# A change to a kernel

A Trainium2 kernel in Tile. Each change is traced through the code before it is run; then its result is given, and at the end why.

## The inputs

From the reference program:

~~~python
D_MODEL = 2048
BATCH = 1
SEQ = 256
DEPTH = 1
A_HEADS = 4
A_DK = 256
A_DV = 512
B_HEADS = 16
B_DK = 128
B_DV = 128
CONV_K = 5
CHUNK = 64
N_BRANCH = 2
D_FF = -(-8 * D_MODEL // (3 * 256)) * 256
EPS = 1e-6
ADA_SCALE = 0.5
A_QK = A_HEADS * A_DK
A_V = A_HEADS * A_DV
B_QKV = 2 * B_HEADS * B_DK + B_HEADS * B_DV
B_V = B_HEADS * B_DV
IN_SIZES = (
    A_QK,
    A_QK,
    A_V,
    A_V,
    2 * A_HEADS,
    2 * A_HEADS,
    B_QKV,
    B_V,
    2 * B_HEADS,
    2 * B_HEADS,
    N_BRANCH * D_MODEL,
)
IN_SPLITS = tuple(int(s) for s in np.cumsum(IN_SIZES)[:-1])
D_IN = int(sum(IN_SIZES))
kernel_name = 'hybrid_mlstm_gdn_bidir_block'
_drawn_inputs = setup_inputs
def setup_inputs(seed: int = 0) -> dict:
    key = jax.random.key(seed)
    ks = jax.random.split(key, 24)
    f32 = jnp.float32
    nrm = lambda k, shape, s: jax.random.normal(k, shape, f32) * s
    gain = lambda k, shape: 1.0 + 0.02 * jax.random.normal(k, shape, f32)
    dt = jnp.exp(jax.random.uniform(ks[10], (DEPTH, 2, B_HEADS), f32, np.log(1e-3), np.log(1e-1)))
    return {
        'x': nrm(ks[0], (BATCH, SEQ, D_MODEL), 1.0),
        'c': nrm(ks[1], (BATCH, D_MODEL), 1.0),
        'ada_w': nrm(ks[2], (DEPTH, D_MODEL, 6 * D_MODEL), ADA_SCALE * D_MODEL ** -0.5),
        'ada_b': nrm(ks[3], (DEPTH, 6 * D_MODEL), 0.02),
        'norm_mix_w': gain(ks[4], (DEPTH, D_MODEL)),
        'w_in': nrm(ks[5], (DEPTH, D_MODEL, D_IN), D_MODEL ** -0.5),
        'mlstm_b_i': nrm(ks[6], (DEPTH, 2, A_HEADS), 0.1),
        'mlstm_b_f': jnp.linspace(3.0, 6.0, A_HEADS, dtype=f32) + nrm(ks[7], (DEPTH, 2, A_HEADS), 0.1),
        'mlstm_norm_w': gain(ks[8], (DEPTH, A_V)),
        'gdn_conv_w': nrm(ks[9], (DEPTH, CONV_K, B_QKV), CONV_K ** -0.5),
        'gdn_A_log': jnp.log(jax.random.uniform(ks[11], (DEPTH, 2, B_HEADS), f32, 1.0, 16.0)),
        'gdn_dt_bias': dt + jnp.log(-jnp.expm1(-dt)),
        'gdn_norm_w': gain(ks[12], (DEPTH, B_V)),
        'w_branch_a': nrm(ks[13], (DEPTH, A_V, D_MODEL), A_V ** -0.5),
        'w_branch_b': nrm(ks[14], (DEPTH, B_V, D_MODEL), B_V ** -0.5),
        'w_out': nrm(ks[15], (DEPTH, D_MODEL, D_MODEL), D_MODEL ** -0.5),
        'norm_ffn_w': gain(ks[16], (DEPTH, D_MODEL)),
        'w_gate_up': nrm(ks[17], (DEPTH, D_MODEL, 2 * D_FF), D_MODEL ** -0.5),
        'w_down': nrm(ks[18], (DEPTH, D_FF, D_MODEL), D_FF ** -0.5),
        'norm_final_w': gain(ks[19], (D_MODEL,)),
    }
def setup_inputs(seed=0):
    import zlib
    import numpy as np
    out = dict(_drawn_inputs(seed))
    spreads = {}
    factors = {'norm_mix_w': 8.0,
     'mlstm_b_i': 8.0,
     'mlstm_norm_w': 8.0,
     'gdn_A_log': 3.093,
     'gdn_norm_w': 8.0,
     'norm_ffn_w': 8.0,
     'norm_final_w': 2.913}
    for name, (base, spread) in spreads.items():
        noise = np.random.default_rng([zlib.crc32(name.encode()), seed]).standard_normal(out[name].shape)
        drawn = base * np.exp(spread * noise) if base else spread * noise
        out[name] = __import__('jax').numpy.asarray(drawn.astype(out[name].dtype))
    for name, factor in factors.items():
        out[name] = (out[name] * factor).astype(out[name].dtype)
    return out
~~~

## The kernel

This version passes the check below. Parts that the changes do not touch are left out, as marked.

~~~python
from contextlib import ExitStack
import numpy as np
import concourse.bass as bass
import concourse.tile as tile
from concourse import mybir
from concourse._compat import with_exitstack
F32 = mybir.dt.float32
F32R = mybir.dt.float32r
AF = mybir.ActivationFunctionType
ALU = mybir.AluOpType
PSUM = bass.MemoryType.PSUM
P = 128
T = 256
D = 2048
KB = D // P
EPS = 1e-6
NH_A, DK_A, DV_A = 4, 256, 512
NH_B, DK_B = 16, 128
FF = 5632
FB = FF // P
KD = 11
GRP = 4
N0 = 4 + 3 * GRP
PK_ADAB = 0
PK_NMIX = 96
PK_NFFN = 112
PK_MNW = 128
PK_GNW = 144
PK_CONV = 160
PK_GB = 400
PK_ALOG = 401
PK_N = 402
CS_D = 0
CS_ID = 128
CS_SGN = 384
CS_OWN = 385
CS_NEXT = 389
CS_HALF = 393
CS_EVEN = 395
CS_ODD = 396
CS_N = 397
@with_exitstack
def hybrid_block(ctx: ExitStack, tc: tile.TileContext, xr, nfr, crow, pk_d, cst_d, ada2, ada4, win0, winb, wint, wba, wbb, wo, wgu, wd, out, dbg=None):
    nc = tc.nc
    V, S, G, PE = nc.vector, nc.scalar, nc.gpsimd, nc.tensor
    def pool(stack, name, bufs=1, **kw):
        return stack.enter_context(tc.tile_pool(name=name, bufs=bufs, **kw))
    cp = pool(ctx, "cp")
    st = pool(ctx, "st")
# ... lines 50 to 53 left out
    crp = pool(ctx, "crp")
    bigA = pool(sa, "bigA", 2, side="right")
    def big(p, dt, name):
        return p.tile([P, KB, T], dt, tag="b16", name=name)
    def order(ins, yes=True):
        return tc.keep_in_program_order(ins) if yes else ins
    def gps(name):
        return g_ps.tile([P, 512], F32, tag="g", name=name)
    row_c = crp.tile([P, D + 2], F32, name="crow")
    pk = cp.tile([P, PK_N], F32, name="pk")
    cst = cp.tile([P, CS_N], F32, name="cst")
    cp.tile([P, 20], F32, name="edge")
    c1 = st.tile([1, D], F32, tag="raw", bufs=3, name="c1")
    S.dma_start(c1, crow.unsqueeze(0))
    S.dma_start(cst[:, CS_ID : CS_ID + P], cst_d[:, CS_ID : CS_ID + P])
    pkn = cp.tile([P, KB], F32, name="pkn")
    S.dma_start(pkn, pk_d[:, PK_NMIX : PK_NFFN])
    S.dma_start(cst[:, CS_SGN:], cst_d[:, CS_SGN:])
    ident = cst[:, CS_ID : CS_ID + P]
    sgn = cst[:, CS_SGN : CS_SGN + 1]
    ones = cp.tile([P, P], F32, name="ones")
    V.memset(ones, 1.0)
    ones1 = ones[:, 0:1]
    onesr = cp.tile([P, P], F32R, name="onesr")
    V.tensor_copy(onesr, ones)
    mods = cp.tile([P, 2, 2, KB], F32R, name="mods")
    epsc = cp.tile([P, 1], F32, name="epsc")
    V.memset(epsc, EPS)
    mod = cp.tile([P, 64], F32, name="mod")
    V.memset(row_c[:, D:], 1.0)
    def c_row(g):
        pc_ = acc_ps.tile([P, 512], F32, tag="acc", name=f"crow{g}")
        order(PE.matmul(pc_, ones[0:1], c1[:, g * 512 : (g + 1) * 512], start=True, stop=True))
        order(S.activation(row_c[:, g * 512 : (g + 1) * 512], pc_, AF.Silu))
    asked, unasked, homes = [], [], [rows_p]
    def ask():
        part, b = unasked.pop(0)
        home = homes.pop(0)
        raw = home.tile([P, D], F32, tag="ada", name=f"ada{part}_{b}")
        order(nc.sync.dma_start(raw, ada4[part - 2, b]))
        asked.append([part, b, raw, home, 0])
    def add():
        part, b, raw, home, _ = asked.pop(0)
        homes.append(home)
        c = (part - 2) * KB + b
        order(V.scalar_tensor_tensor(raw, raw, 1.0, row_c[:, :D], ALU.mult, ALU.mult, accum_out=mod[:, c : c + 1]))
        if b == KB - 1:
            c, o = slice((part - 2) * KB, (part - 1) * KB), PK_ADAB + part * KB
            V.tensor_tensor(mod[:, c], mod[:, c], pk[:, o : o + KB], ALU.add)
    def ada_parts(*parts):
        unasked.extend((part, b) for part in parts for b in range(KB))
    def raw_tile(shape, name):
        return st.tile(shape, F32, tag="raw", bufs=3, name=name)
    behind = []
    def settle(keep=0, only=None):
        now = [f for f in behind if only is None or f.__name__ == only]
        for f in now[: len(now) - keep]:
            behind.remove(f)
            f()
    count, every = [0], [0]
    owed, held = [0], [False]
    beside = [False]
    def sums(n=1):
        while n and (unasked or asked):
            if not asked:
                ask()
            add()
            n -= 1
    def pump():
        count[0] += 1
        for a in asked:
            a[-1] += 1
        if every[0] and count[0] % every[0] == 0:
            owed[0] = 1
        more = bool(unasked and every[0] and homes)
        if asked and owed[0] and asked[0][-1] > 2 and not held[0]:
            owed[0] = 0
            add()
        if more:
            ask()
    def fjob(name, src, done):
        ps = acc_ps.tile([P, 512], F32, tag="acc", name=f"acc_{name}")
# ... lines 136 to 138 left out
        for k0 in range(0, KB, 8):
            wh = st.tile([P, 8, P], F32R, tag="wh", bufs=3, name=f"wh_{name}_{k0}")
            wl = st.tile([P, 8, P], F32R, tag="wl", bufs=3, name=f"wl_{name}_{k0}")
            S.activation(wh, raw[:, k0 : k0 + 8], AF.Copy)
            settle()
            order(V.tensor_tensor(wl, raw[:, k0 : k0 + 8], wh.bitcast(F32), ALU.subtract), beside[0])
            for k in range(8):
                kk = k0 + k
                PE.matmul(o, wh[:, k], woven(hh[:, kk]), start=kk == 0, stop=False)
                PE.matmul(o, wh[:, k], woven(hl[:, kk]), start=False, stop=False)
                PE.matmul(o, wl[:, k], woven(hh[:, kk]), start=False, stop=kk == KB - 1)
            pump()
            if k0:
                done(o.rearrange("p (c h) -> p h c", h=2))
            yield True
    def woven(a, n=2):
        return a.rearrange("p (h c) -> p c h", h=n)
    def tjob(name, chunks, xh, xl, done, early=0, by_token=None, steps=1, parts=((0, slice(0, 512)), (1, slice(0, 512)))):
        raws = {}
        def halves(u, k0):
            if u not in raws:
                raws[u] = raw_tile([P, 4, 512], f"raw_{name}_{u}")
                nc.sync.dma_start(raws[u], chunks[u])
            wh = st.tile([P, 2, 512], F32R, tag="wh", bufs=3, name=f"wh_{name}_{u}_{k0}")
            wl = st.tile([P, 2, 512], F32R, tag="wl", bufs=3, name=f"wl_{name}_{u}_{k0}")
            order(S.activation(wh, raws[u][:, k0 : k0 + 2], AF.Copy), early)
            settle()
            order(V.tensor_tensor(wl, raws[u][:, k0 : k0 + 2], wh.bitcast(F32), ALU.subtract), early or beside[0])
            return wh, wl
        todo = [(u, k0) for u in range(len(chunks)) for k0 in (0, 2)]
        made = []
        for i, q in enumerate(todo[:early]):
            made.append(halves(*q))
            if steps > 1 or i == early - 1:
                yield True
        ps = [acc_ps.tile([P, 512], F32, tag="acc", name=f"acc_{name}_{t}") for t in range(2)]
        last = 4 * len(chunks) - 1
        if by_token:
            todo = todo[:-2]
        for n, (u, k0) in enumerate(todo):
            wh, wl = made.pop(0) if made else halves(u, k0)
            for k in range(2):
                kk = 4 * u + k0 + k
                for t in range(2):
                    c = slice(t * P, (t + 1) * P)
                    order(PE.matmul(ps[t], xh[:, kk, c], woven(wh[:, k]), start=kk == 0, stop=False), early and steps > 1)
                    PE.matmul(ps[t], xl[:, kk, c], woven(wh[:, k]), start=False, stop=False)
                    PE.matmul(ps[t], xh[:, kk, c], woven(wl[:, k]), start=False, stop=kk == last)
            pump()
            if k0:
                if u == len(chunks) - 1:
                    done(ps)
            yield True
            if early and steps > 1:
                if n + early < len(todo):
                    made.append(halves(*todo[n + early]))
                yield True
        if by_token:
            w = [halves(len(chunks) - 1, k0) for k0 in (0, 2)]
            by_token()
            for i, (t, part) in enumerate(parts):
                if i > 1:
                    ps.append(acc_ps.tile([P, 512], F32, tag="acc", name=f"acc_{name}_{i}"))
                c = slice(t * P, (t + 1) * P)
                o = ps[i][:, : part.stop - part.start]
                for k in range(4):
                    kk = last - 3 + k
                    wh, wl = (woven(a[:, k % 2])[:, part.start // 2 : part.stop // 2] for a in w[k // 2])
                    PE.matmul(o, xh[:, kk, c], wh, start=i == 2 and not k, stop=False)
                    PE.matmul(o, xl[:, kk, c], wh, start=False, stop=False)
                    PE.matmul(o, xh[:, kk, c], wl, start=False, stop=kk == last)
                done(t, ps[i], part)
                yield True
    def run(job):
        for _ in job:
            pass
    fills = []
    def fill(n=1):
        while n and fills:
            if next(fills[0], None):
                n -= 1
            else:
                fills.pop(0)
    def split(hi, lo, v):
        S.activation(hi, v, AF.Copy)
        V.tensor_tensor(lo, v, hi.bitcast(F32), ALU.subtract)
    bT = cp.tile([P, 2, 32], F32, name="bT")
    eT = cp.tile([P, 2, 2, 8], F32, name="eT")
    mT = cp.tile([P, 2, 2, 8], F32, name="mT")
# ... lines 228 to 238 left out
    hl = big(bigA, F32R, "hl")
    evp = pool(sa, "evp", side="right")
    fr = pool(sf, "fr", side="right")
    Dm = cst[:, CS_D : CS_D + 384]
    heads, parts = {}, {}
    npad = [0]
    NB = 6
    NP_ = 4
    pads = []
    for i in range(NP_):
        pd = fr.tile([P, T + 4], F32, name=f"pad{i}")
        G.memset(pd, 0.0)
        pads.append(pd)
    als = {}
    def decay_load(h):
        al = als[h] = fr.tile([P, 2, T + 8], F32, tag="al", bufs=2, name=f"al{h}")
        order(G.memset(al[:, :, 0:8], 0.0))
        order(G.dma_start(al[:, :, 8:], alpha_d[:, h].partition_broadcast(P)))
    def gdn_conv(h, j, ps, pin=False):
        if j == 0:
            kq = fr.tile([P, 2, T], F32, tag="kq", bufs=2, name=f"kq{h}")
            vf = fr.tile([P, T], F32, tag="vf", bufs=2, name=f"vf{h}")
            parts[h] = (kq, vf)
            if h == 1:
                decay_load(h)
        kq, vf = parts[h]
        cb = (16 + h, h, 32 + h)[j]
        w = [pk[:, PK_CONV + 5 * cb + i : PK_CONV + 5 * cb + i + 1] for i in range(5)]
        pd = pads[npad[0] % NP_]
        npad[0] += 1
        if ps is not None:
            S.activation(pd[:, 2 : T + 2].rearrange("p (h c) -> p h c", h=2), ps, AF.Copy)
        settle(1)
        cv = fr.tile([P, T], F32, tag="cv", bufs=2, name=f"cv{h}_{j}")
        S.activation(cv, pd[:, 2 : T + 2], AF.Copy, scale=w[2])
        for i in (0, 1, 3, 4):
            order(V.scalar_tensor_tensor(cv, pd[:, i : i + T], w[i], cv, ALU.mult, ALU.add), pin)
        def end():
            order(S.activation(kq[:, j] if j < 2 else vf, cv, AF.Silu))
            if ps is None:
                evict(3 * h + j + 1 + NP_)
        behind.append(end)
    szs = {}
    def keep(dst, fn, name):
        def done(ps):
            ev = evp.tile([P, 2, 512], F32, tag="ev", bufs=1, name=f"ev_{name}")
            for t in range(2):
                S.activation(ev[:, t], ps[t], fn)
            S.dma_start(dst, ev)
        return done
    def keep_f(dst, name):
        def done(ps):
            ev = evp.tile([P, T], F32, tag="evf", bufs=2, name=f"ev_{name}")
            S.activation(ev.rearrange("p (h c) -> p h c", h=2), ps, AF.Copy)
            S.dma_start(dst, ev)
        return done
    def z_job(g, early=0):
        def done(ps):
            szs[g] = evp.tile([P, 2, 512], F32, tag="sz", bufs=1, name=f"sz{g}")
            for t in range(2):
                S.activation(szs[g][:, t], ps[t], AF.Silu)
        return tjob(f"z{g}", [wint[g, u] for u in range(4)], hh, hl, done, early)
    def b_job(h, j):
        return fjob(f"b{h}_{j}", winb[3 * (h - GRP) + j], lambda ps: gdn_conv(h, j, ps))
    def a_qk(h, j):
        return fjob(f"a{h}_{j}", winb[36 + 4 * h + j], keep_f(kq_d[h][j], f"a{h}_{j}"))
    def a_vo(i, h):
        return tjob(
            f"{'vo'[i]}{h}", [wint[4 + 4 * i + h, u] for u in range(4)], hh, hl,
            keep((v_d, o_d)[i][h], (AF.Copy, AF.Sigmoid)[i], f"{'vo'[i]}{h}"),
        )
    def m_job(i, g):
        return tjob(
            f"m{'ab'[i]}{g}", [wint[12 + 4 * i + g, u] for u in range(4)], hh, hl,
            keep((ma_d, mb_d)[i][g], AF.Sigmoid, f"m{'ab'[i]}{g}"),
        )
# ... lines 315 to 317 left out
    def evict(o):
        if o <= 3 * GRP:
            S.activation(pads[(o - 1) % NP_][:, 2 : T + 2], first[o], AF.Copy)
    def gates(w0, zz, first):
# ... lines 322 to 325 left out
        u = w0.tile([P, T], F32, name="u")
        order(S.activation(u, zz, AF.Abs))
        order(S.activation(u, u, AF.Exp, scale=-1.0))
        gdn_conv(0, 0, None, True)
        yield
        ea = w0.tile([P, 1], F32, name="ea")
        order(S.activation(ea, pk[:, PK_ALOG : PK_ALOG + 1], AF.Exp))
        den = w0.tile([P, T], F32, name="gden")
# ... lines 334 to 336 left out
        tr = w0.tile([P, 2, T], F32, name="tr")
# ... lines 338 to 344 left out
        s2 = w0.tile([P, T], F32, name="s2")
        V.tensor_tensor(s2, u, u, ALU.mult)
        poly = w0.tile([P, T], F32, name="poly")
# ... lines 348 to 356 left out
        sp = w0.tile([P, T], F32, name="sp")
        V.scalar_tensor_tensor(sp, zz, 0.0, poly, ALU.max, ALU.add)
        V.tensor_scalar(sp, sp, ea, -1.0, ALU.mult, ALU.mult)
        def factors():
            order(S.activation(s2[32:64], sp[32:64], AF.Exp))
            G.dma_start(alpha_d.rearrange("d h t -> (d h) t"), s2[32:64])
            decay_load(0)
# ... lines 364 to 367 left out
        mm = w0.tile([P, 2, T + 1], F32, name="mm")
        G.memset(mm[64:72], 0.0)
        R = slice(64, 72)
        V.tensor_tensor_scan(mm[R, 0, 1:], fi[R], zz[R], 0.0, ALU.add, ALU.max)
        V.tensor_tensor_scan(mm[R, 1, 0:T][:, ::-1], fi[R, ::-1], zz[R, ::-1], 0.0, ALU.add, ALU.max)
        ex = w0.tile([P, 2, 3, T], F32, name="ex")
# ... lines 374 to 379 left out
        def weights():
            order(S.activation(ex[R], ex[R], AF.Exp))
            for v in range(2):
                r0 = 64 + 4 * v
                G.dma_start(mal_d[v], ex[r0 : r0 + 4, v, 0])
# ... lines 385 to 389 left out
        ev0 = w0.tile([P, D + 2], F32, tag="ra", bufs=5, name="ev0")
# ... lines 391 to 406 left out
    with ExitStack() as s0:
        w0 = pool(s0, "w0")
        x = w0.tile([P, KB, T], F32, name="x")
        ss = w0.tile([P, 2], F32, name="ssx")
        rows = w0.tile([P, T], F32, name="rows")
        xt = []
        for t in range(2):
            xt.append(w0.tile([P, D + 2], F32, tag="ra", bufs=5, name=f"xt{t}"))
# ... lines 415 to 421 left out
        order(S.activation(ss, ss, AF.Sqrt, bias=epsc, scale=1.0 / D))
        def spans(b):
            return (slice(0, 1024), slice(1024, D + 2)) if b == KB - 1 else (slice(0, D + 2),)
        def loads(b):
            ra = [w0.tile([P, D + 2], F32, tag="ra", bufs=5, name=f"ra{b}_{i}") for i in range(2)]
            raw = st.tile([P, N0, P], F32, tag="raw", bufs=3, name=f"raw0_{b}")
            for i in range(2):
                for c in spans(b):
                    order(nc.sync.dma_start(ra[i][:, c], ada2[b, :, i, c]))
            n = 4 if b == KB - 1 else N0
            for o in range(0, N0, n):
                order(nc.sync.dma_start(raw[:, o : o + n], win0[b, :, o : o + n]))
            return ra, raw
        def scale(b, ra):
            m2 = w0.tile([P, 2, 2], F32, tag="m2", bufs=3, name=f"m2_{b}")
            summed(b, ra[0], pkn[:, b : b + 1], m2[:, 0])
            return m2
        def summed(b, rows, f, m):
            cs = spans(b)
            for i, c in enumerate(cs):
                order(V.scalar_tensor_tensor(rows[:, c], rows[:, c], f, row_c[:, c], ALU.mult, ALU.mult, accum_out=m[:, i : i + 1]))
            if len(cs) > 1:
                order(V.tensor_tensor(m[:, 0:1], m[:, 0:1], m[:, 1:2], ALU.add))
        def spread(b):
            order(V.tensor_tensor(x[:, b], x[:, b], rows, ALU.mult))
# ... lines 447 to 449 left out
        dg = w0.tile([P, T], F32, name="dgx")
# ... lines 451 to 459 left out
        prow = acc_ps.tile([P, 512], F32, tag="acc", name="prow")
        order(PE.matmul(prow[:, :T], ones, dg, start=True, stop=True))
        order(S.activation(rows, prow[:, :T], AF.Copy))
        order(S.activation(w0.tile([P, 1], F32, name="warm"), ones1, AF.Exp))
        banks = [acc_ps.tile([P, 512], F32, tag="acc", name=f"first{i}") for i in range(4)]
        banks += [gps(f"first{i}") for i in range(4, 8)]
        first = [banks[o // 2][:, (o % 2) * T : (o % 2 + 1) * T] for o in range(N0)]
        def constants():
            for c in (slice(0, CS_ID), slice(CS_ID + P, CS_SGN)):
                nc.sync.dma_start(cst[:, c], cst_d[:, c])
# ... lines 470 to 488 left out
        wh = [st.tile([P, 8, P], F32R, tag="wh", bufs=3, name=f"wh_first{i}") for i in range(2)]
        wl = [st.tile([P, 8, P], F32R, tag="wl", bufs=3, name=f"wl_first{i}") for i in range(2)]
# ... lines 491 to 499 left out
        zz = w0.tile([P, T], F32, name="zz")
# ... lines 501 to 508 left out
        for i, _ in enumerate(opened):
# ... lines 510 to 514 left out
    ccs = [bk.tile([P, 2, 2, P], F32, name=f"cc{i}") for i in range(NB)]
    R = bk.tile([P, 2, 8, 32], F32, name="R")
    X = bk.tile([P, 2, 8, 2, 32], F32, name="X")
    UL = bk.tile([P, 2, 8, P], F32, name="UL")
# ... lines 519 to 521 left out
    def gdn_phase1(h):
# ... lines 523 to 525 left out
        dec = fr.tile([P, 2, 384], F32, tag="dec", bufs=1, name=f"dec{h}")
        def decay():
            af, ab = al[:, 0, 8:], al[:, 1, 8:]
            for o, a, m in (
                (dec[:, 0, 0:256], af, Dm[:, 128:384]),
                (dec[:, 0, 256:384], af[:, P:], ident),
                (dec[:, 1, 0:256][:, ::-1], ab[:, ::-1], Dm[:, 0:256][:, ::-1]),
                (dec[:, 1, 256:384][:, ::-1], ab[:, 0:P][:, ::-1], ident[:, ::-1]),
            ):
                order(V.tensor_tensor_scan(o, a, m, 0.0, ALU.mult, ALU.add), not h)
        if h >= 2:
            decay()
        kh = fr.tile([P, 2, T], F32R, tag="kqh", bufs=1, name=f"kqh{h}")
        kl = fr.tile([P, 2, T], F32R, tag="kql", bufs=1, name=f"kql{h}")
        S.activation(kh, kq, AF.Copy)
        V.tensor_tensor(kl, kq, kh.bitcast(F32), ALU.subtract)
        sq = fr.tile([P, 2, T], F32, tag="sqkq", bufs=1, name=f"sqkq{h}")
# ... lines 543 to 554 left out
        sm = bk.tile([P, 12], F32, tag="sm", bufs=NB + 1, name=f"sm{h}")
        r4, sig, nsg = sm[:, 0:4], sm[:, 4:8], sm[:, 8:12]
        nn = fr.tile([P, 8], F32, tag="nn", bufs=2, name=f"nn{h}")
# ... lines 558 to 565 left out
        vv = bk.tile([P, 2, P], F32, tag="vv", bufs=NB, name=f"vv{h}")
        for t in range(2):
            S.activation(vv[:, t], vps[:, t * P : (t + 1) * P], AF.Copy, scale=nn[:, t : t + 1])
        mi = fr.tile([P, 4, P], F32, tag="mi", bufs=1, name=f"mi{h}")
        mb = fr.tile([P, 2, P], F32, tag="mb", bufs=1, name=f"mb{h}")
        gg = bk.tile([P, 2, P], F32, tag="gg", bufs=NB, name=f"gg{h}")
        at = bk.tile([P, 2, 384], F32, tag="at", bufs=NB, name=f"at{h}")
# ... lines 573 to 595 left out
        if g not in uus:
            uus[g] = bk.tile([64, 32, 32], F32, tag="uu", bufs=1, name=f"uu{g}")
# ... lines 598 to 609 left out
        def corners():
            for b in range(4):
                r0, c0 = 32 * b, 32 * (b ^ 1)
                order(S.activation(cc[r0 : r0 + 32, 0, :, c0 : c0 + 32], (mb if b % 2 else mi)[r0 : r0 + 32, 0:2, c0 : c0 + 32], AF.Copy))
            for b in range(2):
                r0, c0 = 64 * b, 64 * (b ^ 1)
                order(S.activation(cc[r0 : r0 + 64, 1, :, c0 : c0 + 64], (mb if b else mi)[r0 : r0 + 64, 0:2, c0 : c0 + 64], AF.Copy))
# ... lines 617 to 619 left out
    def gdn_invert(g):
        uu = uus.pop(g)
        tmp = bk.tile([64, 256], F32, tag="utmp", bufs=1, name=f"utmp{g}")
        def store(rows):
            G.dma_start(inv_d[g][:, rows], uu[:, rows])
# ... lines 625 to 644 left out
    def gdn_blocks(g):
        cg = bk.tile([P, 2, 512], F32, tag="uu", bufs=1, name=f"cg{g}")
# ... lines 647 to 651 left out
        def mix(dst, a, ca, b, cb):
            order(V.tensor_scalar(dst, b, cb, None, ALU.mult))
            order(V.scalar_tensor_tensor(dst, a, ca, dst, ALU.mult, ALU.add))
# ... lines 655 to 670 left out
    def gdn_phase2(g, p):
# ... lines 672 to 678 left out
        pt0 = bk.tile([P, 4, P], F32, tag="pt", bufs=2, name=f"pt0_{g}_{p}")
# ... lines 680 to 690 left out
        E_ = p2[:, 0:P]
        Et = bk.tile([P, P], F32, tag="Et", bufs=1, name=f"Et{g}_{p}")
# ... lines 693 to 699 left out
        pt1 = bk.tile([P, 4, P], F32, tag="pt", bufs=2, name=f"pt1_{g}_{p}")
# ... lines 701 to 717 left out
        z = bk.tile([P, 2, 4, P], F32, tag="z", bufs=1, name=f"z{g}_{p}")
        r = bk.tile([P, 2, 2, P], F32, tag="r", bufs=1, name=f"r{g}_{p}")
        pair4 = lambda ps: ps.rearrange("p (e k c) -> p e k c", e=2, k=2)
        def apply(name, rhs, t0, t1):
            ps = pair4(gps(f"{name}_{g}_{p}"))
            for e in range(2):
                PE.matmul(ps[:, e, 0], UL4[:, 0, t0, 2 * p + e], rhs(e)[:, 0], start=True, stop=True)
                PE.matmul(ps[:, e, 1], UL4[:, 1, t1, 2 * p + e], rhs(e)[:, 1], start=True, stop=True)
            for e in range(2):
                sg3 = hd[e][5]
                S.activation(z[:, e, t0], ps[:, e, 0], AF.Copy, scale=sg3[:, t0, 0:1])
                S.activation(z[:, e, 2 + t1], ps[:, e, 1], AF.Copy, scale=sg3[:, t1, 1:2])
# ... lines 730 to 740 left out
        px = gps(f"px_{g}_{p}")
# ... lines 742 to 757 left out
        for e in range(2):
            h, hl_ = 4 * g + 2 * p + e, 2 * p + e
            obt = obp.tile([P, T], F32, tag="obt", bufs=2, name=f"obt{h}")
# ... lines 761 to 763 left out
    def gdn_norm(g, p, po2, rqs):
        ons = [bk.tile([P, 2, P], F32, tag="on", bufs=2, name=f"on{g}_{p}_{e}") for e in range(2)]
        so = bk.tile([P, 3, 2, 2], F32, tag="so", bufs=2, name=f"so{g}_{p}")
# ... lines 767 to 772 left out
        sz = szs[g]
        def scaled():
            order(S.activation(so[:, 1], so[:, 1], AF.Sqrt, bias=epsc, scale=1.0 / (DK_B * DK_B)))
            V.reciprocal(so[:, 1], so[:, 1])
            for e in range(2):
                V.scalar_tensor_tensor(so[:, 2, e], rqs[e], DK_B**-0.5, so[:, 1, e], ALU.mult, ALU.mult)
            for e, t in te:
                c = (2 * p + e) * P
                V.scalar_tensor_tensor(
                    ons[e][:, t], po2[:, (2 * e + t) * P : (2 * e + t + 1) * P], so[:, 2, e, t : t + 1], sz[:, t, c : c + P], ALU.mult, ALU.mult
                )
        behind.append(scaled)
        return ons
    def steps(*gens):
        gens = list(gens)
        while gens:
            gens = [g for g in gens if next(g, "end") != "end"]
            if gens:
                yield
    def drive(gen, n=2):
        for _ in gen:
            fill(n)
    def stream(h0):
        todo = []
        def piece():
            for q in list(todo):
                q[0] -= 1
                if not q[0]:
                    todo.remove(q)
                    next(heads1[q[1]])
# ... lines 803 to 816 left out
    def o_load(g, home):
        o4 = home.tile([P, 4, T], F32, tag="o4", bufs=2 if g else 1, name=f"o4_{g}")
        G.dma_start(o4, ob_d[g].rearrange("h p t -> p h t"))
        return o4
    def mlstm(h):
        mp, load = mq["pool"], G
        bc = mp.tile([P, 2, T], F32, tag="bc", bufs=2, name=f"bc{h}")
        for d in range(2):
            order(load.dma_start(bc[:, d], mal_d[d, h].partition_broadcast(P)), h < 2)
        kq = mp.tile([P, 4, T], F32, tag="mkq", bufs=3, name=f"mkq{h}")
        order(load.dma_start(kq, kq_d[h].rearrange("j p t -> p j t")), h < 2)
        yield
        dec = mp.tile([P, 2, 384], F32, tag="mdec", bufs=2, name=f"mdec{h}")
# ... lines 830 to 846 left out
        vt = mp.tile([P, 2, DV_A], F32, tag="mkq", bufs=3, name=f"vt{h}")
# ... lines 848 to 855 left out
        so = ml.tile([P, 2, DV_A], F32, tag="so", bufs=2, name=f"sgo{h}")
# ... lines 857 to 867 left out
        dn = ml.tile([P, 2, 2], F32, tag="dn", bufs=2, name=f"dn{h}")
# ... lines 869 to 872 left out
        hs = ml.tile([P, 2, DV_A], F32, tag="hs", bufs=2, name=f"hs{h}")
        sq = ml.tile([P, DV_A], F32, tag="sqh", bufs=2, name=f"sqh{h}")
        ss = ml.tile([P, 2], F32, tag="ssh", bufs=2, name=f"ssh{h}")
# ... lines 876 to 888 left out
        S.activation(ss, ss, AF.Sqrt, bias=epsc, scale=1.0 / DV_A)
# ... lines 890 to 906 left out
    after = (0, 1, 2, 1, 2, 2, 2, 2, 4, 0)
    last = (0, 1, 2, 1, 2, 2, 1, 1, 3, 0)
    second = (0, 2, 2, 1, 2, 2, 2, 2, 3, 0)
    for pair in ((0, 1), (2, 3)):
# ... lines 911 to 915 left out
        for n, _ in enumerate(steps(*(heads1[h] for h in pair))):
            fill(3 + n)
    ada_parts(2, 3, 4)
    def invert(g):
        gen = gdn_invert(g)
        next(gen)
        fill(4 if g else 6)
        beside[0] = g > 0
        for _ in gen:
            fill(1)
        beside[0] = False
# ... lines 927 to 969 left out
    pool(sc, "edgeC").tile([P, 56], F32, name="edgeC")
# ... lines 971 to 974 left out
    def o_split(g, o4):
        order(S.activation(obh[:, 4 * g : 4 * g + 4], o4, AF.Copy))
        order(V.tensor_tensor(obl[:, 4 * g : 4 * g + 4], o4, obh[:, 4 * g : 4 * g + 4].bitcast(F32), ALU.subtract))
    def y_b(g):
        gt = gtp.tile([P, 2, 512], F32, tag="gt", bufs=2, name=f"gtb{g}")
        def done(ps):
            for t in range(2):
                V.tensor_tensor(mg[:, t, g * 512 : (g + 1) * 512], gt[:, t], ps[t], ALU.mult)
        for n, x in enumerate(by(g, done)):
            if n == 2:
                order(nc.sync.dma_start(gt, mb_d[g]))
            yield x
    def by(g, done):
        return tjob(f"yb{g}", [wbb[g, u] for u in range(4)], obh, obl, done)
    def y_a(g):
        gt = gtp.tile([P, 2, 512], F32, tag="gt", bufs=2, name=f"gta{g}")
        nc.sync.dma_start(gt, ma_d[g])
        def done(ps):
            c = slice(g * 512, (g + 1) * 512)
            for t in range(2):
                V.tensor_tensor(gt[:, t], gt[:, t], ps[t], ALU.mult)
                V.tensor_tensor(mg[:, t, c], mg[:, t, c], gt[:, t], ALU.add)
        return tjob(f"ya{g}", [wba[g, u] for u in range(4)], hah, hal, done)
    def merged(g, mgh, mgl):
        for e2 in range(2):
            px = gps(f"pxm{g}_{e2}")
            for e in range(2):
                f = 2 * e2 + e
                for t in range(2):
                    PE.transpose(
                        px[:, e * T + t * P : e * T + (t + 1) * P], mg[:, t, g * 512 + f * P : g * 512 + (f + 1) * P], ident
                    )
            b = 4 * g + 2 * e2
            split(mgh[:, b : b + 2], mgl[:, b : b + 2], px.rearrange("p (e t) -> p e t", e=2))
    def y_bs():
        for g in range(4):
            yield from y_b(g)
    o4s.append(o_load(1, ml))
    every[0] = owed[0] = 0
    held[0] = False
    cores = steps(*first2)
    fill(1)
    next(cores)
    fill(2)
    next(cores)
    for g in range(2):
        o_split(g, o4s[g])
        o4s.append(o_load(g + 2, ml))
        if not g:
            next(cores)
    o_split(2, o4s[2])
    fill(1000)
    sq_.close()
    sa.close()
    sd = ExitStack()
    pool(sd, "edgeD", side="right").tile([P, 48], F32, name="edgeD")
    bigD = pool(sd, "bigD", 2, side="right")
    mgp = pool(sd, "mgp", side="right")
    hah, hal = big(bigD, F32R, "hah"), big(bigD, F32R, "hal")
    mg = mgp.tile([P, 2, D], F32, name="mg")
# ... lines 1035 to 1040 left out
    every[0] = 1
    drive(steps(mlstm(2), mlstm(3)), 3)
    fill(1000)
    mgh, mgl = big(bigC, F32R, "mgh"), big(bigC, F32R, "mgl")
    sm_.close()
    sr_ = ExitStack()
    sr = pool(sr_, "sr")
    homes.append(sr)
    every[0] = 3
    gm = sr.tile([P, D], F32, name="gm")
    dgs = {}
    def row_diag(part, g, rp):
        ms = mods[:, part == 5]
        if not g:
            m = mod[:, (part - 2) * KB : (part - 1) * KB]
            V.tensor_copy(ms[:, 0], m)
            V.tensor_tensor(ms[:, 1], m, ms[:, 0].bitcast(F32), ALU.subtract)
        dg = dgs[part, g] = rp.tile([P, 2, 4, P], F32R, tag="dg", bufs=2, name=f"dg{part}_{g}")
        for i in range(2):
            V.tensor_tensor(
                dg[:, i], ident.unsqueeze(1).broadcast_to([P, 4, P]),
                ms[:, i, 4 * g : 4 * g + 4].bitcast(F32).unsqueeze(2).broadcast_to([P, 4, P]), ALU.mult,
            )
    def row_spread(part, g, dst):
        pr = gps(f"row{part}_{g}")
        dg = dgs.pop((part, g)).rearrange("p i e c -> p i (e c)")
        for i in range(2):
            PE.matmul(pr, onesr, woven(dg[:, i]), start=i == 0, stop=i == 1)
        S.activation(woven(dst[:, g * 512 : (g + 1) * 512]), pr.rearrange("p (c h) -> p c h", h=2), AF.Copy)
    for g in range(4):
        for i, _ in enumerate(y_a(g)):
            if g and i == 3:
                merged(g - 1, mgh, mgl)
            if i in (1, 5) and g < 2:
                row_diag(2, 2 * g + i // 4, sr)
            if i in (3, 7) and g < 2:
                row_spread(2, 2 * g + i // 4, gm)
    def o_job(g, front=None):
        return tjob(f"o{g}", [wo[g, u] for u in range(4)], mgh, mgl, lambda *a: done_o(g, *a), by_token=front,
                    parts=((0, slice(0, 512)), (1, slice(0, 256)), (1, slice(256, 512))))
    o_first = o_job(0)
    for _ in range(2):
        next(o_first)
    merged(3, mgh, mgl)
    sw = ExitStack()
    sd.close()
    xp = pool(ctx, "xp", side="right")
    wp = pool(sw, "wp")
    x1 = xp.tile([P, 2, D], F32, name="x1")
    S.dma_start(x1, xr)
    def residual(t, g, ps, gate, ss, rp, hold=False, part=slice(0, 512), acc=None, new=slice(0, 512), between=None):
        c = slice(g * 512 + part.start, g * 512 + part.stop)
        n = slice(g * 512 + new.start, g * 512 + new.stop)
        tm = rp.tile([P, 512], F32, tag="tm", bufs=2, name=f"tm{ss.name}_{t}_{g}_{part.start}")
        order(V.tensor_tensor(tm[:, part], ps[:, : part.stop - part.start], gate[:, c], ALU.mult), hold)
        if between:
            between()
        order(V.tensor_tensor(x1[:, t, c], x1[:, t, c], tm[:, part], ALU.add), hold)
        order(S.activation(tm[:, new], x1[:, t, n], AF.Square, accum_out=ss[:, t, g : g + 1] if acc is None else acc), hold)
    def root():
        order(S.activation(rs1[:, 2:3], ones1, AF.Sqrt))
    def means(ss, rs):
        order(V.tensor_reduce(rs[:, 3:5], ss[:, :, 0:3], mybir.AxisListType.X, ALU.add))
        order(V.tensor_scalar(rs[:, 3:5], rs[:, 3:5], 1.0 / D, EPS, ALU.mult, ALU.add))
    def token_root(rs, t, part=None):
        order(S.activation(rs[:, t : t + 1], rs[:, part or 5 + t :][:, :1], AF.Sqrt, bias=rs[:, 3 + t : 4 + t], scale=1.0 / D))
    def token_rstd(rs, t):
        order(V.reciprocal(rs[:, t : t + 1], rs[:, t : t + 1]))
    ss1 = xp.tile([P, 2, 4], F32, name="ss1")
    rs1 = xp.tile([P, 8], F32, name="rs1")
    sgs, later, xns, hfs = {}, {}, {}, {}
    class Late:
        def __init__(self, key):
            self.key = key
        def __getitem__(self, i):
            return later[self.key][i]
    def gate_done(j):
        def done(ps):
            sgs[j] = later["pool"].tile([P, 2, 512], F32, tag="sg", bufs=2, name=f"sg{j}")
            for t in range(2):
                S.activation(sgs[j][:, t], ps[t], AF.Silu)
        return done
    def gate(j):
        return tjob(f"gt{j}", [wgu[j, 0, u] for u in range(4)], Late("h"), Late("l"), gate_done(j), 0 if j else 2, steps=2)
    gt0 = gate(0)
    affn = xp.tile([P, KB], F32, name="affn")
    sh = ExitStack()
    hp = pool(sh, "hp", side="right")
    def normed(q, t, parts, eng):
        if q not in xns:
            xns[q] = hp.tile([P, 2, 512], F32, tag="sg", bufs=2, name=f"xn{q}")
        o, i = xns[q][:, t, parts], x1[:, t, q * 512 + parts.start : q * 512 + parts.stop]
        if eng is G:
            G.tensor_scalar(o, i, ss1[:, t, 3:4], None, ALU.mult)
        elif eng is V:
            order(V.tensor_scalar(o, i, rs1[:, t : t + 1], None, ALU.mult))
        else:
            order(S.activation(o, i, AF.Copy, scale=rs1[:, t : t + 1]))
    left, right = slice(0, 256), slice(256, 512)
    def last_o(t, ps, part):
        sq = rs1[:, 5 + t : 6 + t]
        if not t:
            residual(0, 3, ps, gm, ss1, wp, True, acc=sq)
            token_root(rs1, 0)
        elif part == left:
            residual(1, 3, ps, gm, ss1, wp, True, acc=sq, new=left)
        else:
            def first_tile():
                order(V.scalar_tensor_tensor(rs1[:, 4:5], sq, 1.0 / D, rs1[:, 4:5], ALU.mult, ALU.add))
                token_rstd(rs1, 0)
                normed(0, 0, left, S)
            residual(1, 3, ps, gm, ss1, wp, True, part, rs1[:, 7:8], part, first_tile)
            token_root(rs1, 1, 7)
            token_rstd(rs1, 1)
    def front_o():
        next(gt0)
        means(ss1, rs1)
    def done_o(g, *a):
        if g == 3:
            last_o(*a)
        else:
            for t, ps in enumerate(a[0]):
                residual(t, g, ps, gm, ss1, wp)
    for g in range(4):
        if g == 3:
            root()
        for i, _ in enumerate(o_job(g, front_o if g == 3 else None) if g else o_first, 0 if g else 2):
            if g == 3 and i == 3:
                every[0] = owed[0] = 0
                sums(P)
                homes.remove(sr)
                V.scalar_tensor_tensor(
                    affn, mod[:, 2 * KB : 3 * KB], 1.0, pk[:, PK_NFFN : PK_NFFN + KB], ALU.add, ALU.mult
                )
    if dbg is not None and "x1" in dbg:
        G.dma_start(dbg["x1"], x1)
    ada_parts(5)
    sw.close()
    sr_.close()
    sc.close()
    pool(ctx, "edgeF").tile([P, 56], F32, name="edgeF")
    fp = pool(ctx, "fp")
    hfh = hp.tile([P, KB, T], F32R, name="hfh")
    hfl = hp.tile([P, KB, T], F32R, name="hfl")
    later.update(pool=hp, h=hfh, l=hfl)
    ffh = fp.tile([P, FB, T], F32R, name="ffh")
    ffl = fp.tile([P, FB, T], F32R, name="ffl")
    def block(b):
        px = gps(f"pxn{b}")
        for t in range(2):
            f = b % 4 * P
            order(PE.transpose(px[:, t * P : (t + 1) * P], xns[b // 4][:, t, f : f + P], ident))
        hfs[b] = hp.tile([P, T], F32, tag="hf", bufs=2, name=f"hf{b}")
        f, m = affn[:, b : b + 1], mod[:, KB + b : KB + b + 1]
        def scaled():
            if b % 2 and b > 2:
                order(S.activation(hfs[b], px[:, 0:T], AF.Identity, scale=f, bias=m))
            else:
                order(V.tensor_scalar(hfs[b], px[:, 0:T], f, m, ALU.mult, ALU.add))
        def high():
            if b % 2 and b > 2:
                order(S.activation(hfh[:, b], hfs[b], AF.Copy))
            else:
                order(S.activation(hfh[:, b], px[:, 0:T], AF.Identity, scale=f, bias=m))
        return scaled, high
    def low(b):
        order(V.tensor_tensor(hfl[:, b], hfs.pop(b), hfh[:, b].bitcast(F32), ALU.subtract))
    def pair(b, split):
        (s0, h0), (s1, h1) = block(b), block(b + 1)
        s0()
        split()
        h0()
        s1()
        h1()
        low(b)
        low(b + 1)
    normed(0, 1, left, V)
    for t in range(2):
        normed(0, t, right, S)
    order(S.activation(ss1[:, :, 3], rs1[:, 0:2], AF.Copy))
    for b in range(2):
        scaled, high = block(b)
        scaled()
        high()
    low(0)
    low(1)
    pair(2, lambda: next(gt0))
    for t in range(2):
        normed(1, t, slice(0, 512), G)
    for b in range(2, KB, 2):
        next(gt0)
        if b + 2 < KB:
            pair(b + 2, lambda: next(gt0))
        else:
            next(gt0)
        if b % 4 == 0 and b < 12:
            for t in range(2):
                normed(b // 4 + 1, t, slice(0, 512), G)
    next(gt0)
    every[0] = 8
    for j in range(FB // 4):
        run(gate(j) if j else gt0)
        sg = sgs.pop(j)
        run(tjob(f"up{j}", [wgu[j, 1, u] for u in range(4)], hfh, hfl,
                 lambda ps: [V.tensor_tensor(sg[:, t], sg[:, t], ps[t], ALU.mult) for t in range(2)]))
        for e2 in range(2):
            px = gps(f"pxf{j}_{e2}")
            for e in range(2):
                f = 2 * e2 + e
                for t in range(2):
                    PE.transpose(px[:, e * T + t * P : e * T + (t + 1) * P], sg[:, t, f * P : (f + 1) * P], ident)
            b = 4 * j + 2 * e2
            split(ffh[:, b : b + 2], ffl[:, b : b + 2], px.rearrange("p (e t) -> p e t", e=2))
    sh.close()
    dp = pool(ctx, "dp", side="right")
    gf = dp.tile([P, D], F32, name="gf")
    nf = dp.tile([P, D], F32, name="nf")
# ... lines 1258 to 1262 left out
    ss2 = xp.tile([P, 2, 4], F32, name="ss2")
    rs2 = xp.tile([P, 8], F32, name="rs2")
    def finish(t):
        token_root(rs2, t)
        token_rstd(rs2, t)
        r = rs2[:, t : t + 1]
        for g in (2, 0, 3, 1):
# ... lines 1270 to 1274 left out
            else:
                order(S.activation(o, o, AF.Copy, scale=r))
        for g in (2, 0, 3, 1):
            c = slice(g * 512, (g + 1) * 512)
            order((S if t and g == 1 else nc.sync).dma_start(out[:, t, c], x1[:, t, c]))
    def front_d():
        means(ss2, rs2)
        root()
    for g in range(4):
        c = slice(g * 512, (g + 1) * 512)
        def done_d(*a, g=g):
            if g == 3:
                residual(a[0], g, a[1], gf, ss2, dp, True, acc=rs2[:, 5 + a[0] : 6 + a[0]])
                finish(a[0])
            else:
                for t, ps in enumerate(a[0]):
                    residual(t, g, ps, gf, ss2, dp)
        run(tjob(f"d{g}", [wd[g, u] for u in range(KD)], ffh, ffl, done_d, by_token=front_d if g == 3 else None))
        if g < 3:
            for t in range(2):
                V.tensor_tensor(x1[:, t, c], x1[:, t, c], nf[:, c], ALU.mult)
def _blocks(w, nb, kb=KB):
    k, n = w.shape
    return np.ascontiguousarray(w.reshape(kb, P, nb, P).transpose(2, 1, 0, 3))
def _woven(w, n=2):
    return np.ascontiguousarray(w.reshape(*w.shape[:-1], -1, n).swapaxes(-1, -2)).reshape(w.shape)
def _groups(w):
    k, n = w.shape
    return _woven(w.reshape(k // 512, 4, P, n // 512, 512).transpose(3, 0, 2, 1, 4))
def _fm(v):
    return v.reshape(-1, P).T
def _arrays(x, c, ada_w, ada_b, norm_mix_w, w_in, mlstm_b_i, mlstm_b_f, mlstm_norm_w, gdn_conv_w,
# ... lines 1307 to 1330 left out
    w = w_in[0]
    col = lambda o, n=P: np.arange(o, o + n)
    parts = []
    for h in range(NH_B):
        for s in (1, 0, 2):
            parts.append(col(6160 + s * 2048 + h * P))
    for h in range(NH_A):
        parts += [col(1024 + h * 256, 256), col(h * 256, 256)]
    gate = np.zeros((D, P), np.float32)
    gate[:, 0:32] = w[:, 14352:14384]
    gate[:, 32:64] = w[:, 14384:14416]
    gate[:, 64:72] = w[:, 6144:6152]
# ... lines 1343 to 1347 left out
    bias = np.zeros((2, KB, P, 2), np.float32)
# ... lines 1349 to 1364 left out
        "wo": _groups(w_out[0]),
# ... lines 1366 to 1368 left out
def kernel(**inputs):
# ... lines 1370 to 1373 left out
    args = [
        nc.dram_tensor(name, a.shape, mybir.dt.from_np(a.dtype), kind="ExternalInput").ap() for name, a in arrays.items()
    ]
    args.append(nc.dram_tensor("outT", (P, 2, D), F32, kind="ExternalOutput").ap())
# ... lines 1378 to 1383 left out
~~~

## The check

Each version is built for the chip and then run in the instruction-level simulator with its race detector on. The run must end, and the outputs must be finite and agree with the reference within bounds. A version can fail by a data race, a semaphore race, a deadlock, NaN or inf, wrong values, a read of memory that it has not written, or a refusal by the build. The simulator fills memory that was never written with NaN and refuses most reads of bytes that still belong to an earlier tile. Tile gives a tile its slot at its first write; tiles of one tag take their slots in the order in which the code first writes them, while other ready work may be reordered; a deadlock over slots is found when the kernel is built.

## Change 1, to the kernel above

~~~diff
--- before.py
+++ after.py
@@ -153,14 +153,15 @@
             yield True
     def woven(a, n=2):
         return a.rearrange("p (h c) -> p c h", h=n)
-    def tjob(name, chunks, xh, xl, done, early=0, by_token=None, steps=1, parts=((0, slice(0, 512)), (1, slice(0, 512)))):
+    def tjob(name, chunks, xh, xl, done, early=0, by_token=None, steps=1, late=2, lead=None, parts=((0, slice(0, 512)), (1, slice(0, 512)))):
         raws = {}
         def halves(u, k0):
             if u not in raws:
                 raws[u] = raw_tile([P, 4, 512], f"raw_{name}_{u}")
                 nc.sync.dma_start(raws[u], chunks[u])
-            wh = st.tile([P, 2, 512], F32R, tag="wh", bufs=3, name=f"wh_{name}_{u}_{k0}")
-            wl = st.tile([P, 2, 512], F32R, tag="wl", bufs=3, name=f"wl_{name}_{u}_{k0}")
+            home = lead if lead and not u else st
+            wh = home.tile([P, 2, 512], F32R, tag="wh", bufs=2 if home is lead else 3, name=f"wh_{name}_{u}_{k0}")
+            wl = home.tile([P, 2, 512], F32R, tag="wl", bufs=2 if home is lead else 3, name=f"wl_{name}_{u}_{k0}")
             order(S.activation(wh, raws[u][:, k0 : k0 + 2], AF.Copy), early)
             settle()
             order(V.tensor_tensor(wl, raws[u][:, k0 : k0 + 2], wh.bitcast(F32), ALU.subtract), early or beside[0])
@@ -174,7 +175,20 @@
         ps = [acc_ps.tile([P, 512], F32, tag="acc", name=f"acc_{name}_{t}") for t in range(2)]
         last = 4 * len(chunks) - 1
         if by_token:
-            todo = todo[:-2]
+            ends, todo = todo[-late:], todo[:-late]
+        if lead:
+            for t in range(2):
+                for k in range(4):
+                    hi, lo = (woven(a[:, k % 2]) for a in made[k // 2])
+                    c = slice(t * P, (t + 1) * P)
+                    for a, w in ((xh, hi), (xh, lo), (xl, hi)):
+                        order(PE.matmul(ps[t], a[:, k, c], w, start=not k and w is hi and a is xh, stop=False))
+                    if k % 2:
+                        yield True
+                        if t:
+                            made.append(halves(*todo[k // 2 + 2]))
+                            yield True
+            todo, made = todo[2:], made[2:]
         for n, (u, k0) in enumerate(todo):
             wh, wl = made.pop(0) if made else halves(u, k0)
             for k in range(2):
@@ -194,15 +208,15 @@
                     made.append(halves(*todo[n + early]))
                 yield True
         if by_token:
-            w = [halves(len(chunks) - 1, k0) for k0 in (0, 2)]
+            w = [halves(*q) for q in ends]
             by_token()
             for i, (t, part) in enumerate(parts):
                 if i > 1:
                     ps.append(acc_ps.tile([P, 512], F32, tag="acc", name=f"acc_{name}_{i}"))
                 c = slice(t * P, (t + 1) * P)
                 o = ps[i][:, : part.stop - part.start]
-                for k in range(4):
-                    kk = last - 3 + k
+                for k in range(2 * late):
+                    kk = last + 1 - 2 * late + k
                     wh, wl = (woven(a[:, k % 2])[:, part.start // 2 : part.stop // 2] for a in w[k // 2])
                     PE.matmul(o, xh[:, kk, c], wh, start=i == 2 and not k, stop=False)
                     PE.matmul(o, xl[:, kk, c], wh, start=False, stop=False)
@@ -1076,7 +1090,7 @@
             if i in (3, 7) and g < 2:
                 row_spread(2, 2 * g + i // 4, gm)
     def o_job(g, front=None):
-        return tjob(f"o{g}", [wo[g, u] for u in range(4)], mgh, mgl, lambda *a: done_o(g, *a), by_token=front,
+        return tjob(f"o{g}", [wo[g, u] for u in range(4)], mgh, mgl, lambda *a: done_o(g, *a), by_token=front, late=3,
                     parts=((0, slice(0, 512)), (1, slice(0, 256)), (1, slice(256, 512))))
     o_first = o_job(0)
     for _ in range(2):
@@ -1121,11 +1135,17 @@
                 S.activation(sgs[j][:, t], ps[t], AF.Silu)
         return done
     def gate(j):
-        return tjob(f"gt{j}", [wgu[j, 0, u] for u in range(4)], Late("h"), Late("l"), gate_done(j), 0 if j else 2, steps=2)
-    gt0 = gate(0)
+        return tjob(f"gt{j}", [wgu[j, 0, u] for u in range(4)], Late("h"), Late("l"), gate_done(j), 0 if j else 2, steps=2, lead=None if j else xq)
     affn = xp.tile([P, KB], F32, name="affn")
     sh = ExitStack()
     hp = pool(sh, "hp", side="right")
+    hfh = hp.tile([P, KB, T], F32R, name="hfh")
+    hfl = hp.tile([P, KB, T], F32R, name="hfl")
+    later.update(pool=hp, h=hfh, l=hfl)
+    sl = ExitStack()
+    xq = pool(sl, "xq", side="right")
+    gt0 = gate(0)
+    scaling = {}
     def normed(q, t, parts, eng):
         if q not in xns:
             xns[q] = hp.tile([P, 2, 512], F32, tag="sg", bufs=2, name=f"xn{q}")
@@ -1136,24 +1156,57 @@
             order(V.tensor_scalar(o, i, rs1[:, t : t + 1], None, ALU.mult))
         else:
             order(S.activation(o, i, AF.Copy, scale=rs1[:, t : t + 1]))
-    left, right = slice(0, 256), slice(256, 512)
+    left, right, whole = slice(0, 256), slice(256, 512), slice(0, 512)
+    def turned(t):
+        px = gps(f"pxn_{t}")
+        for b in range(4):
+            order(PE.transpose(px[:, b * P : (b + 1) * P], xns[0][:, t, b * P : (b + 1) * P], ident))
+        scaling[t] = px, xq.tile([P, 4, P], F32, tag="hf4", bufs=1, name=f"hf4_{t}")
+    def factors_of(b):
+        return affn[:, b : b + 1], mod[:, 3 * KB + b : 3 * KB + b + 1]
+    def high1(t, b):
+        f, m = factors_of(b)
+        order(S.activation(hfh[:, b, t * P : (t + 1) * P], scaling[t][0][:, b * P : (b + 1) * P], AF.Identity, scale=f, bias=m))
+    def low1(t, b):
+        f, m = factors_of(b)
+        px, hf = scaling[t]
+        c = slice(t * P, (t + 1) * P)
+        order(V.tensor_scalar(hf[:, b], px[:, b * P : (b + 1) * P], f, m, ALU.mult, ALU.add))
+        order(V.tensor_tensor(hfl[:, b, c], hf[:, b], hfh[:, b, c].bitcast(F32), ALU.subtract))
+    def share(t):
+        order(S.activation(ss1[:, t, 3:4], rs1[:, t : t + 1], AF.Copy))
+        normed(1, t, whole, G)
     def last_o(t, ps, part):
         sq = rs1[:, 5 + t : 6 + t]
         if not t:
             residual(0, 3, ps, gm, ss1, wp, True, acc=sq)
             token_root(rs1, 0)
         elif part == left:
-            residual(1, 3, ps, gm, ss1, wp, True, acc=sq, new=left)
+            def first_tile():
+                token_rstd(rs1, 0)
+                normed(0, 0, right, V)
+                normed(0, 0, left, S)
+            residual(1, 3, ps, gm, ss1, wp, True, acc=sq, new=left, between=first_tile)
+            share(0)
         else:
-            def first_tile():
+            turned(0)
+            def first_block():
+                high1(0, 0)
+                low1(0, 0)
                 order(V.scalar_tensor_tensor(rs1[:, 4:5], sq, 1.0 / D, rs1[:, 4:5], ALU.mult, ALU.add))
-                token_rstd(rs1, 0)
-                normed(0, 0, left, S)
-            residual(1, 3, ps, gm, ss1, wp, True, part, rs1[:, 7:8], part, first_tile)
+                high1(0, 1)
+                high1(0, 2)
+            residual(1, 3, ps, gm, ss1, wp, True, part, rs1[:, 7:8], part, first_block)
             token_root(rs1, 1, 7)
+            high1(0, 3)
+            low1(0, 1)
+            low1(0, 2)
             token_rstd(rs1, 1)
+            normed(0, 1, right, V)
+            normed(0, 1, left, S)
+            share(1)
+            low1(0, 3)
     def front_o():
-        next(gt0)
         means(ss1, rs1)
     def done_o(g, *a):
         if g == 3:
@@ -1165,6 +1218,8 @@
         if g == 3:
             root()
         for i, _ in enumerate(o_job(g, front_o if g == 3 else None) if g else o_first, 0 if g else 2):
+            if g == 3 and i in (2, 4):
+                next(gt0)
             if g == 3 and i == 3:
                 every[0] = owed[0] = 0
                 sums(P)
@@ -1178,13 +1233,6 @@
     sw.close()
     sr_.close()
     sc.close()
-    pool(ctx, "edgeF").tile([P, 56], F32, name="edgeF")
-    fp = pool(ctx, "fp")
-    hfh = hp.tile([P, KB, T], F32R, name="hfh")
-    hfl = hp.tile([P, KB, T], F32R, name="hfl")
-    later.update(pool=hp, h=hfh, l=hfl)
-    ffh = fp.tile([P, FB, T], F32R, name="ffh")
-    ffl = fp.tile([P, FB, T], F32R, name="ffl")
     def block(b):
         px = gps(f"pxn{b}")
         for t in range(2):
@@ -1214,20 +1262,19 @@
         h1()
         low(b)
         low(b + 1)
-    normed(0, 1, left, V)
+    next(gt0)
+    next(gt0)
+    turned(1)
+    for b in range(4):
+        high1(1, b)
+        low1(1, b)
+    next(gt0)
+    pair(4, lambda: next(gt0))
+    next(gt0)
+    pair(6, lambda: next(gt0))
     for t in range(2):
-        normed(0, t, right, S)
-    order(S.activation(ss1[:, :, 3], rs1[:, 0:2], AF.Copy))
-    for b in range(2):
-        scaled, high = block(b)
-        scaled()
-        high()
-    low(0)
-    low(1)
-    pair(2, lambda: next(gt0))
-    for t in range(2):
-        normed(1, t, slice(0, 512), G)
-    for b in range(2, KB, 2):
+        normed(2, t, whole, G)
+    for b in range(6, KB, 2):
         next(gt0)
         if b + 2 < KB:
             pair(b + 2, lambda: next(gt0))
@@ -1237,6 +1284,11 @@
             for t in range(2):
                 normed(b // 4 + 1, t, slice(0, 512), G)
     next(gt0)
+    sl.close()
+    pool(ctx, "edgeF").tile([P, 56], F32, name="edgeF")
+    fp = pool(ctx, "fp")
+    ffh = fp.tile([P, FB, T], F32R, name="ffh")
+    ffl = fp.tile([P, FB, T], F32R, name="ffl")
     every[0] = 8
     for j in range(FB // 4):
         run(gate(j) if j else gt0)
~~~

### Trace

1. The diff in order.
 - `tjob`: gains `late`, `lead`. `halves` takes `wh`/`wl` from `lead` (2 buffers) for u=0, else from `st` (3 buffers). `ends, todo` splits off the last `late` pairs. A `lead` block does token tile 0, then 1, over kk 0..3. The tail loops `2 * late` blocks from `last + 1 - 2 * late`.
 - `o_job`: `late=3`.
 - `gate`: `lead=xq` for j=0. `hfh`, `hfl`, `later` move up; new pool `xq` on the right side; `gt0` is made after it.
 - New `turned`, `factors_of`, `high1`, `low1`, `share`; `last_o` rewritten. They touch one `g` bank per token tile, `hf4`, `affn`, `mod`, `hfh`, `hfl`, `ss1`, `xns`.
 - `front_o` loses `next(gt0)`; the loop gains it at i = 2 and 4 of g=3.
 - The feed-forward front is rewritten; `ffh`, `ffl` now come after `sl.close()`.

2. `o_job` with late=3. `todo` has 8 pairs, so 5 remain and `ends` = (2,2), (3,0), (3,2). With last = 15, kk starts at 10, and pair (2,2) is 4·2+2 = 10; the last trip is k=5, kk=15, `w[2]`. These agree. For g = 0..2 `by_token` is None, `ends` is unset, and the tail is skipped.
 Does the third part lose kk 0..9, since its bank starts fresh at kk=10? The left call leaves `part=slice(0, 512)`, so all of `ps[1]`, including the early sums of the right half, goes into `x1`; the right call adds only its new bank. The sum is whole.

3. Slots. Three tail `wh` tiles are live and tag `wh` of `st` has 3 buffers. Could `gt0` hold one of them? Its u=0 tiles come from `home = lead if lead and not u else st`, so from `xq`. Its next `st` tile comes only in the trips after `ada_parts(5)`. For `raw` the first writes run o3_0, o3_1, gt0_0, o3_2, o3_3; o3_2 waits for o3_0 and o3_3 for o3_1, both read earlier in the code. No cycle appears.

4. `lead` block by hand. Yields 1 and 2 make pairs (0,0) and (0,2), at i=2 and i=4 of g=3. Yields 3 and 4 are t=0, k=1 and k=3. For t=1, k=1 yields and appends `todo[2]`; k=3 yields and appends `todo[3]`, reaching yield 8. Then `todo[2:]` leaves 6 pairs and `made[2:]` leaves two prepared ones. Six more pairs at two yields each give 20.
 The calls: 2 in the loop, 2 before `turned(1)`, 1 after it, 1 in `pair(4)`, 1, 1 in `pair(6)`, ten over b=6..14, and 1 last, so 19; `run(gt0)` takes the rest. The start flag holds for k=0 with `hi` and `xh` only, once per bank `ps[t]`, and the first later kk is 4.
 The matmuls of kk=4,5 come at b=6, after `pair(4)`; those of kk=14,15 come in the last call, after `pair(14)` at b=12. Each block of `hfh`/`hfl` is written before its reader in code order.

5. `last_o` order. t=0: `residual`, `token_root(rs1, 0)`. Left: `first_tile` takes the reciprocal and writes both halves of `xns[0][:, 0]`. `share(0)` writes `ss1[:, 0, 3:4]` before G reads it. Right: `turned(0)` transposes `xns[0][:, 0]`, already complete. `rs1[:, 4:5]` is adjusted inside `first_block`, before `token_root(rs1, 1, 7)` uses it as bias. G reads only SBUF here, as the Trainium skill's PSUM page requires, since GpSimd cannot access PSUM. `low1` on V has one PSUM input and an SBUF output, within that page's limit.

6. `hf4` has 1 buffer and two tiles. `hf4_1` is first written in `low1(1, 0)`, after `low1(0, 3)`, the last reader of `hf4_0`. `xns` uses tag `sg` with 2 buffers: `xns[2]` is first written after `turned(1)` has read `xns[0]`, and `xns[3]` at b=8, after `pair(6)` read `xns[1]`. Both are safe.

7. The scalars of `high1`. `factors_of` returns `affn[:, b : b + 1], mod[:, 3 * KB + b : 3 * KB + b + 1]`. Who writes that second column? `add` writes `mod[:, c : c + 1]` with `c = (part - 2) * KB + b`. Part 2 fills 0..15, part 3 fills 16..31, part 4 fills 32..47, part 5 fills 48..63. With KB=16, `3 * KB + b` is 48..51 for b = 0..3, which is part 5.
 `block`, kept for b ≥ 4, uses `mod[:, KB + b : KB + b + 1]`, columns 16 on, which is part 3. `affn` uses columns 32..47, part 4. `row_diag(part, ...)` treats part 5 as a row gate. So the shift in `factors_of` is the wrong group.

8. Are columns 48..51 written when read? `ada_parts(2, 3, 4)` queues 48 items; `sums(P)` at g=3, i=3 drains them. `ada_parts(5)` stands after the loop over g, while `high1(0, 0)` runs inside `last_o` in that loop, at the last part of g=3. No part 5 item is even queued then. `high1(1, b)` does come after `ada_parts(5)`, but `every[0]` is 0 until `every[0] = 8`, so `pump` asks nothing. Tile orders only the later part 5 writes behind these reads.
 The printed lines show no other writer of `mod`. `mod` lies in `cp`, open for the whole kernel, so those bytes hold the never-written fill. `high1(0, 0)` on S takes column 48 as `bias`, and `low1(0, 0)` on V takes it as a scalar.

9. Remaining places. `xq` sits above `hp` on the right, and `sl` closes before `sh`. `xq` adds 18 KiB; the total during the o jobs cannot be formed, as pool lines are left out.

10. Weighing. The jobs, slots and yields close. The certain fault is step 8: `mod[:, 48]` is read before anything writes it, on every schedule. It would turn into NaN in `hfh` and onward, but the read of unwritten bytes is met first. Had the bytes been written, the values would still be the wrong group. The forecast is a failure at that read, with NaN as the alternative way it may be reported.

Verdict before the run: it reads memory that it has not written, or goes out of bounds (chance of passing: 3 in 100).

### Result

The version read memory that it had not written, or went out of bounds.

~~~text
RuntimeError: Attempt to read data for sbuf tensor mod_93 (id: 15) accessed memory that's uninitialized
~~~

## Trying a fix

Step 7 of the trace found the wrong columns and step 8 the missing writer. The message names `mod_93`, the tile `mod`, and `factors_of` reads its columns 48 to 51. The shift must come from part 3, at `KB + b`, as `block` takes it; no other printed reader repeats the slip.

~~~diff
--- before.py
+++ after.py
@@ -1164,5 +1164,5 @@
         scaling[t] = px, xq.tile([P, 4, P], F32, tag="hf4", bufs=1, name=f"hf4_{t}")
     def factors_of(b):
-        return affn[:, b : b + 1], mod[:, 3 * KB + b : 3 * KB + b + 1]
+        return affn[:, b : b + 1], mod[:, KB + b : KB + b + 1]
     def high1(t, b):
         f, m = factors_of(b)
~~~

Columns 16 to 19 belong to part 3, which `ada_parts(2, 3, 4)` queues and `sums(P)` drains at i = 3 of g = 3, before `last_o` runs. `affn` is written there too. The patch adds no tile and no instruction. The remaining risk is a fault that the first one hid. The build already got past allocation, which leaves out the space on the right side with `xq`, `hfh` and `hfl` open and an order of slots in `st`. Chance of passing: 88 in 100.

The patched version passed the check.

The patched version passed the check, so the forecast held; it was not run on a chip. The pass also settles the risk the forecast kept open, a fault that the first one hid, as far as the check goes. The patch cures the fault: blocks 0 to 3 now take the shift that `block` takes. It adds no order and gives up no part of the change, and its one hunk was tested alone.

## Why change 1 failed

The rule comes from the check: for most reads, bytes of a tile may be read only after a write to that tile has filled them. A tile filled part by part, as `mod` is by `add`, offers a column only once its part has been queued and summed.

Before the change, every block took its shift through `block`, at `mod[:, KB + b : KB + b + 1]`, from a part already summed by `sums(P)`.

By the code a chip would be harmed too (not run): it would add leftover SBUF bytes as the shift of blocks 0 to 3, and even filled columns would hold part 5, which `row_diag` treats as a gate.

The trace in hindsight. The forecast of the trace was right, and by the real cause: steps 7 and 8 together decided it. Recounted and holding: kk starting at 10 in the tail, 20 yields of `gt0` against 19 calls, and 18 KiB for `xq`. The result settles step 10's doubt in favour of the refused read over a NaN report. The pass of the patched version shows that the check, build and simulator together, finds no fault in the slots, the `raw` order, `hf4` or the early `hfh`, and that the space fits, a sum that step 9 left open for unprinted pool lines. Step 8's search for another writer of `mod` covered printed lines only; the message bears it out for the bytes read.

To carry over. When a change writes a second copy of an indexed read from a tile filled part by part, compute its columns, match them to the writer's formula, and check that that part has been queued and drained before the first read.
